# A change to a kernel

A Trainium2 kernel in Tile. Each change is traced through the code before it is run; then its result is given, and at the end why.

## The reference

~~~python
import jax
import jax.numpy as jnp
from jax import lax
import numpy as np
D_MODEL = 2048
BATCH = 1
SEQ = 512
DEPTH = 1
GRID_W = 64
N_MIXERS = 2
N_NA_LAYERS = (DEPTH + N_MIXERS - 1) // N_MIXERS
N_MLA_LAYERS = DEPTH // N_MIXERS
RMS_EPS = 1e-6
NA_HEADS = 16
NA_HEAD_DIM = 128
NA_WIDTH = NA_HEADS * NA_HEAD_DIM
NA_KH_MAX = 8
NA_KW = 16
MLA_HEADS = 16
Q_LORA_RANK = 512
KV_LORA_RANK = 512
QK_NOPE_DIM = 128
QK_ROPE_DIM = 64
QK_HEAD_DIM = QK_NOPE_DIM + QK_ROPE_DIM
V_HEAD_DIM = 128
MLA_WIDTH = MLA_HEADS * V_HEAD_DIM
MLA_IN_DIM = Q_LORA_RANK + KV_LORA_RANK + QK_ROPE_DIM + MLA_WIDTH
ROPE_THETA = 10000.0
Q_BLOCK = 128
kernel_name = "hybrid_na_mla_sandwich_encoder"
def rms_norm(x, g):
    xf = x.astype(jnp.float32)
    y = xf * lax.rsqrt(jnp.mean(xf * xf, axis=-1, keepdims=True) + RMS_EPS)
    return (y * g.astype(jnp.float32)).astype(x.dtype)
def rope_tables(length):
    inv_freq = 1.0 / (ROPE_THETA ** (jnp.arange(0, QK_ROPE_DIM, 2, dtype=jnp.float32) / QK_ROPE_DIM))
    ang = jnp.arange(length, dtype=jnp.float32)[:, None] * inv_freq[None, :]
    return jnp.cos(ang), jnp.sin(ang)
def apply_rope(x, cos, sin):
    xf = x.astype(jnp.float32)
    x1, x2 = xf[..., 0::2], xf[..., 1::2]
    c, s = cos[None, :, None, :], sin[None, :, None, :]
    out = jnp.stack([x1 * c - x2 * s, x1 * s + x2 * c], axis=-1)
    return out.reshape(x.shape).astype(x.dtype)
def neighbourhood_attention(q, k, v, rpb):
    B, L, H, Dh = q.shape
    rows = L // GRID_W
    kh = min(NA_KH_MAX, rows)
    kw = NA_KW
    qg = q.reshape(B, rows, GRID_W, H, Dh)
    kg = k.reshape(B, rows, GRID_W, H, Dh)
    vg = v.reshape(B, rows, GRID_W, H, Dh)
    col = jnp.arange(GRID_W)
    col_start = jnp.clip(col - kw // 2, 0, GRID_W - kw)
    col_idx = col_start[:, None] + jnp.arange(kw)[None, :]
    dc = col_idx - col[:, None] + (kw - 1)
    scale = Dh ** -0.5
    def one_row(r):
        row_start = jnp.clip(r - kh // 2, 0, rows - kh)
        k_rows = lax.dynamic_slice_in_dim(kg, row_start, kh, axis=1)
        v_rows = lax.dynamic_slice_in_dim(vg, row_start, kh, axis=1)
        k_nb = jnp.take(k_rows, col_idx, axis=2)
        v_nb = jnp.take(v_rows, col_idx, axis=2)
        q_r = lax.dynamic_index_in_dim(qg, r, axis=1, keepdims=False)
        s = jnp.einsum('bqhd,bxqyhd->bhqxy', q_r, k_nb).astype(jnp.float32) * scale
        dr = row_start + jnp.arange(kh) - r + (NA_KH_MAX - 1)
        bias = rpb[:, dr[None, :, None], dc[:, None, :]]
        s = s + bias[None].astype(jnp.float32)
        p = jax.nn.softmax(s.reshape(B, H, GRID_W, kh * kw), axis=-1)
        p = p.reshape(B, H, GRID_W, kh, kw).astype(v.dtype)
        return jnp.einsum('bhqxy,bxqyhd->bqhd', p, v_nb)
    out = lax.map(one_row, jnp.arange(rows))
    return jnp.transpose(out, (1, 0, 2, 3, 4)).reshape(B, L, H * Dh)
def dense_attention(q, k, v, scale):
    B, L, H, Dq = q.shape
    Dv = v.shape[-1]
    nb = L // Q_BLOCK
    qb = jnp.transpose(q.reshape(B, nb, Q_BLOCK, H, Dq), (1, 0, 2, 3, 4))
    def one_block(qi):
        s = jnp.einsum('bqhd,bkhd->bhqk', qi, k).astype(jnp.float32) * scale
        p = jax.nn.softmax(s, axis=-1).astype(v.dtype)
        return jnp.einsum('bhqk,bkhd->bqhd', p, v)
    o = lax.map(one_block, qb)
    return jnp.transpose(o, (1, 0, 2, 3, 4)).reshape(B, L, H * Dv)
def na_mixer(h, w_in, rpb):
    B, L, _ = h.shape
    q, k, v, z = jnp.split(h @ w_in, 4, axis=-1)
    shp = (B, L, NA_HEADS, NA_HEAD_DIM)
    o = neighbourhood_attention(q.reshape(shp), k.reshape(shp), v.reshape(shp), rpb)
    return o, z
def mla_mixer(h, w_in, q_norm, w_q_b, kv_norm, w_kv_b):
    B, L, _ = h.shape
    splits = [Q_LORA_RANK, Q_LORA_RANK + KV_LORA_RANK, Q_LORA_RANK + KV_LORA_RANK + QK_ROPE_DIM]
    c_q, c_kv, k_rope, z = jnp.split(h @ w_in, splits, axis=-1)
    q = (rms_norm(c_q, q_norm) @ w_q_b).reshape(B, L, MLA_HEADS, QK_HEAD_DIM)
    kv = (rms_norm(c_kv, kv_norm) @ w_kv_b).reshape(B, L, MLA_HEADS, QK_NOPE_DIM + V_HEAD_DIM)
    cos, sin = rope_tables(L)
    q = jnp.concatenate([q[..., :QK_NOPE_DIM], apply_rope(q[..., QK_NOPE_DIM:], cos, sin)], axis=-1)
    k_r = apply_rope(k_rope[:, :, None, :], cos, sin)
    k = jnp.concatenate([kv[..., :QK_NOPE_DIM],
                         jnp.broadcast_to(k_r, (B, L, MLA_HEADS, QK_ROPE_DIM))], axis=-1)
    v = kv[..., QK_NOPE_DIM:]
    o = dense_attention(q, k, v, QK_HEAD_DIM ** -0.5)
    return o, z
def setup_inputs(seed: int = 0) -> dict:
    key = jax.random.key(seed)
    ks = jax.random.split(key, 13)
    def w(k, shape, fan_in):
        return jax.random.normal(k, shape, jnp.float32) * fan_in ** -0.5
    def gain(k, shape):
        return 1.0 + 0.05 * jax.random.normal(k, shape, jnp.float32)
    return {
        "x": jax.random.normal(ks[0], (BATCH, SEQ, D_MODEL), jnp.float32),
        "norm_pre": gain(ks[1], (DEPTH, D_MODEL)),
        "norm_post": gain(ks[2], (DEPTH, D_MODEL)),
        "na_w_in": w(ks[3], (N_NA_LAYERS, D_MODEL, 4 * NA_WIDTH), D_MODEL),
        "na_rpb": 0.1 * jax.random.normal(ks[4], (N_NA_LAYERS, NA_HEADS, 2 * NA_KH_MAX - 1, 2 * NA_KW - 1), jnp.float32),
        "na_w_out": w(ks[5], (N_NA_LAYERS, NA_WIDTH, D_MODEL), NA_WIDTH),
        "mla_w_in": w(ks[6], (N_MLA_LAYERS, D_MODEL, MLA_IN_DIM), D_MODEL),
        "mla_q_norm": gain(ks[7], (N_MLA_LAYERS, Q_LORA_RANK)),
        "mla_w_q_b": w(ks[8], (N_MLA_LAYERS, Q_LORA_RANK, MLA_HEADS * QK_HEAD_DIM), Q_LORA_RANK),
        "mla_kv_norm": gain(ks[9], (N_MLA_LAYERS, KV_LORA_RANK)),
        "mla_w_kv_b": w(ks[10], (N_MLA_LAYERS, KV_LORA_RANK, MLA_HEADS * (QK_NOPE_DIM + V_HEAD_DIM)), KV_LORA_RANK),
        "mla_w_out": w(ks[11], (N_MLA_LAYERS, MLA_WIDTH, D_MODEL), MLA_WIDTH),
    }
def reference(x, norm_pre, norm_post, na_w_in, na_rpb, na_w_out, mla_w_in, mla_q_norm,
              mla_w_q_b, mla_kv_norm, mla_w_kv_b, mla_w_out):
    for i in range(DEPTH):
        h = rms_norm(x, norm_pre[i])
        j = i // N_MIXERS
        if i % N_MIXERS == 0:
            o, z = na_mixer(h, na_w_in[j], na_rpb[j])
            w_out = na_w_out[j]
        else:
            o, z = mla_mixer(h, mla_w_in[j], mla_q_norm[j], mla_w_q_b[j], mla_kv_norm[j], mla_w_kv_b[j])
            w_out = mla_w_out[j]
        y = (o * jax.nn.silu(z)) @ w_out
        x = x + rms_norm(y, norm_post[i])
    return x
_drawn_inputs = setup_inputs
def setup_inputs(seed=0):
    import zlib
    import numpy as np
    out = dict(_drawn_inputs(seed))
    spreads = {}
    factors = {}
    for name, (base, spread) in spreads.items():
        noise = np.random.default_rng([zlib.crc32(name.encode()), seed]).standard_normal(out[name].shape)
        drawn = base * np.exp(spread * noise) if base else spread * noise
        out[name] = jnp.asarray(drawn.astype(out[name].dtype))
    for name, factor in factors.items():
        out[name] = (out[name] * factor).astype(out[name].dtype)
    return out
~~~

## The kernel

This version passes the check below.

~~~python
from contextlib import ExitStack
import numpy as np
import concourse.bass as bass
import concourse.tile as tile
from concourse import mybir
from concourse._compat import with_exitstack
from concourse.masks import make_identity
F32 = mybir.dt.float32
F32R = mybir.dt.float32r
AF = mybir.ActivationFunctionType
ALU = mybir.AluOpType
P = 128
D = 2048
L = 512
GRID_W = 64
ROWS = L // GRID_W
HEADS = 16
HD = 128
KW = 16
KT = D // P
EPS = 1e-6
SCALE = HD ** -0.5
NEG = -1.0e30
TBL = 48
WARM = 12
SHIFT = P // 2
NSTEP = HEADS // 2
NPASS = 7
KH = KT // 2
SLOTS = NPASS * KH
FIRST = 2 * KT
PLAIN = (0, NSTEP)
SPAN = [FIRST if step in PLAIN else SLOTS for step in range(NSTEP + 2)]
LAST = NSTEP + 1
A11, S1, A12, N2, A22, N4, N3 = range(NPASS)
B11, B12, B21, B22 = range(4)
LATE = (6, 0, 1, 3, 4, 5, 2)
NRAW = 4
AHEAD = 2
class InOrder:
    def __init__(self, tc, engine):
        self.tc, self.engine = tc, engine
    def __getattr__(self, name):
        f = getattr(self.engine, name)
        return lambda *args, **kwargs: self.tc.keep_in_program_order(f(*args, **kwargs))
@with_exitstack
def na_block(ctx: ExitStack, tc: tile.TileContext, xT, x, gpre, gpost, w, rpb, out):
    nc = tc.nc
    sync, dve, act = (InOrder(tc, e) for e in (nc.sync, nc.vector, nc.scalar))
    PSUM = bass.MemoryType.PSUM
    cp = ctx.enter_context(tc.tile_pool(name="cp", bufs=1))
    wp = ctx.enter_context(tc.tile_pool(name="wp", bufs=3))
    ag = ctx.enter_context(tc.tile_pool(name="ag", bufs=1))
    ap = ctx.enter_context(tc.tile_pool(name="ap", bufs=4))
    sp = ctx.enter_context(tc.tile_pool(name="sp", bufs=1))
    pm = ctx.enter_context(tc.tile_pool(name="pm", bufs=1, space=PSUM))
    px = ctx.enter_context(tc.tile_pool(name="px", bufs=2, space=PSUM))
    dp = ctx.enter_context(tc.tile_pool(name="dp", bufs=1, space=bass.MemoryType.DRAM))
    def small(tag, name, dt=F32):
        return ap.tile([P, L], dt, tag=tag, name=name)
    def pair(name):
        return ap.tile([P, 2, L], F32, tag="c", name=name, bufs=6)
    gcol = cp.tile([P, KT], F32, name="gcol")
    nc.scalar.dma_start(gcol, gpre)
    ident = cp.tile([P, P], F32, name="ident")
    make_identity(nc, ident)
    ones = sp.tile([P, P], F32, tag="bm", name="ones")
    nc.vector.memset(ones, 1.0)
    warm = px.tile([P, P], F32, tag="T", name="warm")
    for i in range(WARM):
        nc.tensor.matmul(warm, ones, ones, start=True, stop=True)
    mhalf = cp.tile([P, 4], F32, name="mhalf")
    nc.gpsimd.memset(mhalf, -0.5)
    edge = {}
    for i, zero in ((0, slice(0, 64)), (3, slice(192, 256))):
        edge[i] = cp.tile([P, 256], F32, name=f"edge{i}")
        nc.gpsimd.memset(edge[i][:, zero], 0.0)
    rows = cp.tile([P, 16], F32, name="rows")
    rc, rcy, ms, msy = (rows[:, i : i + 4] for i in range(0, 16, 4))
    part = cp.tile([P, 4, 4], F32, name="part")
    AT = {}
    for k in range(KH):
        for n, ops in enumerate(((A11,), (N4, S1), (A12, A22), (N2, N3))):
            t = ag.tile([P, len(ops), 2, 256], F32R, tag=f"a{k}_{n}", name=f"a{k}_{n}")
            for i, o in enumerate(ops):
                AT[k, o] = (t, i)
    def A(k, o):
        t, i = AT[k, o]
        return t[:, i]
    T = [cp.tile([P, L], F32, name=f"t{k}") for k in range(KH)]
    def load_t(step, q, k):
        (sync if step == 1 and q == B11 else nc.sync).dma_start(T[k], w[step, q, k])
    Z = {}
    wsum = dp.tile([KH, P, L], F32, name="wsum")
    def load_z(k):
        Z[k] = cp.tile([P, L], F32, tag="zw", name=f"zw{k}", bufs=2)
        nc.sync.dma_start(Z[k], w[LAST, B12, k])
    def keep_z(k):
        nc.sync.dma_start(wsum[k], Z.pop(k))
    X = {}
    def load_x(k):
        kk = k % KH
        if k >= KH:
            X[k] = small("v" if kk < 4 else "z", f"x{k}")
        elif kk < 4:
            X[k] = small("qk", f"x{k}")
        else:
            if kk % 2 == 0:
                X["c", kk] = pair(f"x{k}")
            X[k] = X["c", kk - kk % 2][:, kk % 2, :]
        nc.sync.dma_start(X[k], xT[k])
    def split_a(k, src, o, scalar=None, vector=None):
        t, i = AT[k, o]
        src = src.rearrange("p (a b) -> p a b", b=256)
        n = src.shape[1]
        hi, lo = t[:, i : i + n, 0, :], t[:, i : i + n, 1, :]
        (scalar or nc.scalar).copy(hi, src)
        (vector or nc.vector).tensor_tensor(lo, src, hi.bitcast(F32), ALU.subtract)
    def take(k, scalar=None):
        if k < KH:
            split_a(k, X[k][:, 0:256], A11, scalar)
            split_a(k, X[k][:, 256:512], N4, scalar)
        else:
            split_a(k - KH, X[k], A12)
    def take_x(k):
        scalar = act if k < 4 else nc.scalar
        scalar.activation(X[k], X[k], AF.Copy, scale=gcol[:, k : k + 1])
        take(k, scalar)
    def sum_x(k):
        x0, x1 = X[k], X[k + KH]
        h0, h1 = slice(0, 256), slice(256, 512)
        dve.tensor_tensor(x1[:, h1], x0[:, h1], x1[:, h1], ALU.subtract)
        dve.tensor_tensor(x0[:, h1], x0[:, h0], x0[:, h1], ALU.subtract)
        dve.tensor_tensor(x0[:, h0], x0[:, h0], x1[:, h1], ALU.subtract)
        dve.tensor_tensor(x1[:, h0], x1[:, h0], x0[:, h0], ALU.subtract)
    x_v = x.rearrange("(r c) d -> c r d", c=GRID_W)
    out_v = out.rearrange("(r c) d -> c r d", c=GRID_W)
    def square_x(i):
        j, n = divmod(i, 2)
        ns = slice(2 * n * L, 2 * (n + 1) * L)
        t = pair(f"sq{i}")
        if j == 0:
            sync.dma_start(t[0:64], x_v[56:64, :, ns])
            sync.dma_start(t[64:128], x_v[0:8, :, ns])
        else:
            sync.dma_start(t, x_v[16 * j - 8 : 16 * j + 8, :, ns])
        return lambda: act.activation(t, t, AF.Square, accum_out=part[:, j, n : n + 1])
    def rstd():
        nc.vector.reduce_sum(ms, part[:, :, 0:2], axis=mybir.AxisListType.X)
        nc.vector.tensor_scalar(ms, ms, 1.0 / D, EPS, ALU.mult, ALU.add)
        nc.gpsimd.tensor_tensor(rc, ms, mhalf, ALU.pow)
    N = sum(SPAN)
    def base(step):
        return sum(SPAN[:step])
    def where(m):
        step = 0
        while m >= SPAN[step]:
            m -= SPAN[step]
            step += 1
        p, k = divmod(m, KT if step in PLAIN else KH)
        return step, LATE[p] if step == LAST else p, k
    def is_raw(m):
        step, p, _ = where(m)
        return step in PLAIN or p not in ((0, 1, 6) if step == LAST else (0, 6))
    def late_prep(m):
        i, rest = divmod(m - (N - 4 * KH + 1), 3)
        return [N - KH + i] if 0 <= i < KH and not rest else []
    def sum_prep(m):
        m -= base(NSTEP)
        at_m = {6 + 2 * k: [k] for k in range(KH)}
        for k in range(KH):
            at_m.setdefault(22 + 2 * k if k < KH - 2 else 15 + 2 * k, []).append(KH + k)
        return [N + j for j in at_m.get(m, ())]
    raws, at_prep = {}, {}
    preps = [j for m in range(N - KH) for j in [m] + late_prep(m) + sum_prep(m)]
    place = {m: i for i, m in enumerate(preps)}
    seq = [m for m in preps if m >= N or is_raw(m)]
    for i, m in enumerate(seq):
        e = max(place[m] - 6, place[seq[i - NRAW]] if i >= NRAW else 0)
        if i > 2:
            at_prep.setdefault(preps[e], []).append(m)
    def load_raw(m):
        raws[m] = wp.tile([P, L], F32, tag="raw", name=f"raw{m}", bufs=NRAW)
        if m >= N:
            i, k = divmod(m - N, KH)
            nc.sync.dma_start(raws[m], w[LAST, (B11, B22)[i], k])
            return
        step, p, k = where(m)
        if step in PLAIN:
            src = w[step, (B11, B12, B21, B22)[p + 2 * (k // KH)], k % KH]
        else:
            src = w[step, (None, B12, B21, B22, B21, B22, B22)[p], k]
        (nc.scalar if m < 2 else nc.sync).dma_start(raws[m], src)
    W = {}
    def prep(m):
        if m >= N:
            i, k = divmod(m - N, KH)
            t = T[k] if i and k < KH - 2 else Z[k]
            nc.vector.tensor_tensor(t, t, raws.pop(m), ALU.add)
            for r in at_prep.get(m, ()):
                load_raw(r)
            return
        step, p, k = where(m)
        plain = step in PLAIN
        if step == 0 and p == 0:
            take_x(k)
        src = raws.pop(m) if is_raw(m) else Z[k] if (step, p) == (LAST, 6) and k >= KH - 2 else T[k]
        if not plain and p in (1, 3, 4) and (step, p) != (LAST, 1):
            nc.vector.tensor_tensor(T[k], T[k], src, ALU.add)
            src = T[k]
        if m >= N - KH:
            hi, lo = (A(k, o).rearrange("p a b -> p (a b)") for o in (S1, N3))
        else:
            hi, lo = (wp.tile([P, L], F32R, tag=t, name=f"{t}{m}") for t in ("hi", "lo"))
        W[m] = (hi, lo)
        if m == 0:
            nc.vector.tensor_copy(hi, src)
        else:
            (act if m < 4 else nc.scalar).copy(hi, src)
        nc.vector.tensor_tensor(lo, src, hi.bitcast(F32), ALU.subtract)
        if plain:
            if step == 0 and p == 1 and k >= KH:
                load_t(1, B11, k - KH)
        elif p == 4 and step < LAST:
            load_t(step, B12, k)
        elif p == 5 and step < LAST:
            nc.vector.tensor_tensor(T[k], T[k], src, ALU.add)
        elif p == 6 and (step + 1 < NSTEP or step == LAST and k < KH - 2):
            load_t(min(step + 1, LAST), B11, k)
        elif p == 0 and step == LAST:
            nc.sync.dma_start(T[k], wsum[k])
        for r in at_prep.get(m, ()):
            load_raw(r)
    U, C = {}, {}
    def chain(p):
        return "XYXYZYZ"[p]
    def begins(step, p):
        return p in (0, 1, 6 if step == LAST else 4)
    def mm_plain(m):
        step, n, k = where(m)
        if k == 0:
            if n == 0:
                U[n] = [pm.tile([P, L], F32, tag=f"u{j}", name=f"u{step}_0_{j}") for j in range(4)]
            else:
                U[n] = [px.tile([P, L], F32, tag="ST"[j // 2], name=f"u{step}_1_{j}") for j in range(4)]
        hi, lo = W.pop(m)
        kk = k % KH
        a = (A(kk, A11), A(kk, N4)) if k < KH else (A(kk, A12), A(kk, A22))
        ops = [
            (a[j // 2][:, i, j % 2 * P : j % 2 * P + P], w, j, i2)
            for i2, (i, w) in enumerate(((0, hi), (1, hi), (0, lo)))
            for j in range(4)
        ]
        if k == KT - 1:
            ops.sort(key=lambda op: op[2])
        for l, r, j, i in ops:
            nc.tensor.matmul(U[n][j], l, r, start=k == 0 and i == 0, stop=k == KT - 1 and i == 2)
            if step and k == KT - 1 and i == 2:
                finish(n, j, U[n][j], small(("v", "qk")[n], f"y{n}_{j}"))
    def take_first(n, j):
        c = C.setdefault(0, {})
        name = ("11", "12", "21", "22")[n + j // 2 * 2]
        if j % 2 == 0:
            c[name] = pair(f"c{name}_0")
        if n == 0:
            nc.scalar.copy(c[name][:, j % 2, :], U[n][j])
        else:
            nc.scalar.activation(c[name][:, j % 2, :], U[n][j], AF.Copy, scale=rc[:, j : j + 1])
    def mm_seven(m):
        step, p, k = where(m)
        c = chain(p)
        if begins(step, p) and k == 0:
            b = (step + (c == "Y")) % 2
            if step == LAST and c == "X":
                U[c] = [px.tile([P, L], F32, tag="T", name=f"u{step}{c}{s}") for s in range(2)]
            else:
                U[c] = [pm.tile([P, L], F32, tag=f"u{2 * b + s}", name=f"u{step}{c}{s}") for s in range(2)]
        if m >= N - KH:
            s, kk = divmod(2 * k, KH)
            for j in (kk, kk + 1):
                products(N - KH + j, (s,))
            if kk + 2 == KH:
                finish(2, s, U["X"][s], C[LAST]["11"][:, s, :])
                final(s)
        else:
            products(m, (0, 1))
            W.pop(m)
            if k == KH - 1:
                combine(step, p)
    def products(m, halves):
        step, p, k = where(m)
        c = chain(p)
        hi, lo = W[m]
        a = A(k, p)
        ops = [(a[:, i, s * P : (s + 1) * P], w, s, n) for n, (i, w) in enumerate(((0, hi), (1, hi), (0, lo))) for s in halves]
        if k == KH - 1:
            ops.sort(key=lambda op: op[2])
        for l, r, s, n in ops:
            nc.tensor.matmul(
                U[c][s],
                l,
                r,
                start=begins(step, p) and k == 0 and n == 0,
                stop=k == KH - 1 and n == 2,
                skip_group_check=True,
            )
    def combine(step, p):
        u = U[chain(p)]
        c = C.setdefault(step, {})
        if step == LAST:
            combine_last(c, u, p)
        elif p == 0:
            c["12"] = pair(f"s1_{step}")
            for s in range(2):
                nc.scalar.copy(c["12"][:, s, :], u[s])
        elif p == 1:
            c["21"] = pair(f"s5_{step}")
            for s in range(2):
                nc.scalar.copy(c["21"][:, s, :], u[s])
        elif p == 2:
            c["11"] = pair(f"c11_{step}")
            for s in range(2):
                nc.scalar.activation(c["11"][:, s, :], u[s], AF.Copy, scale=rc[:, s : s + 1])
        elif p == 3:
            c["22"] = pair(f"e_{step}")
            for s in range(2):
                nc.vector.tensor_tensor(c["22"][:, s, :], u[s], c["12"][:, s, :], ALU.subtract)
            nc.vector.tensor_tensor(c["21"], c["22"], c["21"], ALU.subtract)
        elif p == 4:
            for s in range(2):
                nc.vector.tensor_tensor(c["22"][:, s, :], u[s], c["22"][:, s, :], ALU.add)
        elif p == 5:
            for s in range(2):
                nc.vector.tensor_tensor(c["12"][:, s, :], u[s], c["12"][:, s, :], ALU.subtract)
            for s in range(2):
                scale_c(c["12"], s, 0)
        else:
            for s in range(2):
                nc.vector.tensor_tensor(c["21"][:, s, :], u[s], c["21"][:, s, :], ALU.subtract)
                nc.vector.tensor_tensor(c["22"][:, s, :], c["22"][:, s, :], u[s], ALU.subtract)
            for s in range(2):
                scale_c(c["21"], s, 2)
            for s in range(2):
                scale_c(c["22"], s, 2)
    def combine_last(c, u, p):
        if p == 6:
            c["22"] = pair("s7")
            for s in range(2):
                nc.scalar.copy(c["22"][:, s, :], u[s])
        elif p == 0:
            c["12"], c["11"] = pair("s1"), pair("c11")
            for s in range(2):
                nc.scalar.copy(c["12"][:, s, :], u[s])
                nc.vector.tensor_tensor(c["22"][:, s, :], u[s], c["22"][:, s, :], ALU.add)
        elif p == 1:
            c["21"] = pair("s5")
            for s in range(2):
                nc.vector.tensor_tensor(c["21"][:, s, :], u[s], c["12"][:, s, :], ALU.add)
        else:
            for key in {3: ("22", "21"), 4: ("21",), 5: ("12",)}[p]:
                for s in range(2):
                    nc.vector.tensor_tensor(c[key][:, s, :], u[s], c[key][:, s, :], ALU.subtract)
            if p == 5:
                for s in range(2):
                    finish(3, s, c["12"][:, s, :])
    def scale_c(t, s, j):
        nc.scalar.activation(t[:, s, :], t[:, s, :], AF.Copy, scale=rc[:, j + s : j + s + 1])
    T_of, q_of, k_of, z_of, v_of, bm_of, s_of, p_of, pt_of, col_of = ({} for _ in range(10))
    graw = dp.tile([HEADS, P, L], F32, name="graw")
    def split_v(pr, half):
        src = C[pr][("12", "22")[half]][:, :, 0:256]
        hi = ap.tile([P, 2, 256], F32R, tag="v", name=f"vh{pr}_{half}")
        lo = ap.tile([P, 2, 256], F32R, tag="v", name=f"vl{pr}_{half}")
        nc.scalar.copy(hi, src)
        nc.vector.tensor_tensor(lo, src, hi.bitcast(F32), ALU.subtract)
        v_of[pr, half] = (hi, lo)
    def turn(h, kind):
        pr, b = divmod(h, 2)
        cols, at = (("12", "22"), 256 + b * P) if kind == "z" else (("11", "21"), 2 * b * P + (kind == "k") * P)
        t = px.tile([P, L], F32, tag="T", name=f"t{kind}{h}")
        for j in range(4):
            src = C[pr][cols[j // 2]][:, j % 2, at : at + P]
            if j:
                dst = t[:, j * P - SHIFT : (j + 1) * P - SHIFT]
            else:
                dst = bass.AP(t.tensor, t.offset + L - SHIFT, [t.ap[0], [SHIFT - L, 2], [1, SHIFT]])
            nc.tensor.transpose(dst, src, ident)
        T_of[h, kind] = t
    def split_q(h):
        t = T_of.pop((h, "q"))
        hi, lo = small("qk", f"q{h}h", F32R), small("qk", f"q{h}l", F32R)
        nc.scalar.activation(hi, t, AF.Copy, scale=SCALE)
        nc.vector.scalar_tensor_tensor(lo, t, SCALE, hi.bitcast(F32), ALU.mult, ALU.subtract)
        q_of[h] = (hi, lo)
    def split(t, name):
        hi, lo = small("qk", f"{name}h", F32R), small("qk", f"{name}l", F32R)
        nc.scalar.copy(hi, t)
        nc.vector.tensor_tensor(lo, t, hi.bitcast(F32), ALU.subtract)
        return hi, lo
    def split_k(h):
        k_of[h] = split(T_of.pop((h, "k")), f"k{h}")
    def gate0(h):
        t = T_of[h, "z"]
        a, m = small("z", f"za{h}"), small("z", f"zm{h}")
        nc.scalar.activation(a, t, AF.Abs)
        nc.scalar.activation(m, t, AF.Relu, scale=-1.0)
        z_of[h] = (a, m)
    def gate1(h):
        a, m = z_of[h]
        nc.scalar.activation(a, a, AF.Tanh, scale=0.5)
        nc.scalar.activation(m, m, AF.Exp, scale=-1.0)
    def gate2(h):
        a, m = z_of[h]
        nc.vector.scalar_tensor_tensor(a, a, 1.0, m, ALU.add, ALU.mult)
        nc.vector.tensor_tensor(m, T_of.pop((h, "z")), a, ALU.mult)
        z_of[h] = m
    def load_bias(h):
        bm_of[h] = sp.tile([P, 3, 256], F32, tag="bm", name=f"bm{h}")
        nc.sync.dma_start(bm_of[h], rpb[h])
    WIN = {0: (0, 64), 1: (64, 256), 2: (192, 0), 3: (256, 192)}
    VALID = {0: (64, 256), 1: (0, 256), 2: (0, 256), 3: (0, 192)}
    def scores(h, a):
        qh, ql = q_of[h]
        kh, kl = k_of[h]
        s = px.tile([P, L], F32, tag="S", name=f"s{h}_{a}")
        for i in ((0, 1), (3, 2))[a]:
            tok, col = WIN[i]
            for n, (l, r) in enumerate(((qh, kh), (qh, kl), (ql, kh))):
                nc.tensor.matmul(
                    s[:, col : col + 256], l[:, i * P : (i + 1) * P], r[:, tok : tok + 256], start=n == 0, stop=n == 2
                )
        s_of[h, a] = s
    def add_bias(h, a):
        if a == 0:
            col = sp.tile([P, 16], F32, tag="col", name=f"col{h}")
            col_of[h] = [col[:, i : i + 4] for i in range(0, 16, 4)]
        mx, _, nm, _ = col_of[h]
        for i in ((0, 1), (3, 2))[a]:
            lo, hi = VALID[i]
            base = 256 * (i % 2)
            p = edge[i] if i in (0, 3) else sp.tile([P, 256], F32, tag=f"p{i}", name=f"p{h}_{i}")
            nc.vector.tensor_tensor_reduce(
                out=p[:, lo:hi],
                in0=s_of[h, a][:, base + lo : base + hi],
                in1=bm_of[h][:, (0, 1, 1, 2)[i], lo:hi],
                op0=ALU.add,
                op1=ALU.max,
                scale=1.0,
                scalar=-3.0e38,
                accum_out=mx[:, i : i + 1],
            )
            p_of[h, i] = p
        c = slice(2 * a, 2 * a + 2)
        nc.vector.tensor_scalar(nm[:, c], mx[:, c], -1.0, None, ALU.mult)
    def exps(h, a):
        _, sm, nm, rs = col_of[h]
        for i in ((0, 1), (3, 2))[a]:
            lo, hi = VALID[i]
            p = p_of[h, i][:, lo:hi]
            nc.scalar.activation(p, p, AF.Exp, bias=nm[:, i : i + 1], accum_out=sm[:, i : i + 1])
        c = slice(2 * a, 2 * a + 2)
        nc.vector.reciprocal(rs[:, c], sm[:, c])
    def norm(h, a):
        rs = col_of[h][3]
        for i in ((0, 1), (3, 2))[a]:
            lo, hi = VALID[i]
            p = p_of[h, i][:, lo:hi]
            nc.scalar.activation(p, p, AF.Copy, scale=rs[:, i : i + 1])
    def turn_p(h, a):
        src = (((0, 0), (3, 1), (0, 1), (1, 0)), ((1, 1), (2, 0), (2, 1), (3, 0)))[a]
        t = px.tile([P, L], F32, tag="T", name=f"pt{h}_{a}")
        for j, (i, half) in enumerate(src):
            nc.tensor.transpose(t[:, j * P : (j + 1) * P], p_of[h, i][:, half * P : (half + 1) * P], ident)
        T_of[h, a] = t
    def split_p(h, a):
        pt_of[h, a] = split(T_of.pop((h, a)), f"pt{h}_{a}")
    def pv(h):
        o = px.tile([P, L], F32, tag="T", name=f"o{h}")
        pr, b = divmod(h, 2)
        first = True
        for j, a, half, dst in (
            (0, 0, 0, bass.AP(o.tensor, o.offset, [o.ap[0], [3 * P, 2], [1, P]])),
            (2, 1, 0, o[:, P : 3 * P]),
            (1, 0, 1, o[:, 0 : 2 * P]),
            (3, 1, 1, o[:, 2 * P : 4 * P]),
        ):
            ph, pl = pt_of[h, a]
            vh, vl = (t[:, j % 2, b * P : (b + 1) * P] for t in v_of[pr, j // 2])
            m = slice(half * 256, half * 256 + 256)
            for n, (l, r) in enumerate(((vh, ph), (vh, pl), (vl, ph))):
                rr = r[:, m]
                if j == 0:
                    rr = rr.rearrange("p (a b) -> p a b", b=P)
                nc.tensor.matmul(dst, l, rr, start=first, stop=(j == 3 and n == 2), skip_group_check=True)
                first = False
        T_of[h, "o"] = o
    def gated(h):
        g = z_of[h]
        nc.vector.scalar_tensor_tensor(g, T_of.pop((h, "o")), 0.5, g, ALU.mult, ALU.mult)
        if h >= HEADS - 2:
            X[h] = g
    def keep_g(h):
        if h < HEADS - 2:
            nc.gpsimd.dma_start(graw[h], z_of[h])
    def fetch_g(h):
        if h < KH:
            X[h] = T[h]
        else:
            if h % 2 == 0:
                X["c", h] = pair(f"gr{h}")
            X[h] = X["c", h - h % 2][:, h % 2, :]
        nc.gpsimd.dma_start(X[h], graw[h])
    beside = {}
    def at(m, f, *args):
        beside.setdefault(m, []).append(lambda: f(*args))
    HEAD = (
        (0, turn, "k"),
        (1, split_k),
        (1, turn, "q"),
        (2, split_q),
        (2, turn, "z"),
        (3, gate0),
        (3, scores, 0),
        (4, gate1),
        (5, scores, 1),
        (5, add_bias, 0),
        (6, gate2),
        (7, exps, 0),
        (8, add_bias, 1),
        (10, exps, 1),
        (12, norm, 0),
        (13, norm, 1),
        (15, turn_p, 0),
        (16, split_p, 0),
        (17, turn_p, 1),
        (18, split_p, 1),
        (20, pv),
        (21, gated),
        (23, keep_g),
    )
    def when(h, c):
        pr, b = divmod(h, 2)
        m = base(pr + 1)
        return m + c + (3, 26)[b] if pr < NSTEP - 1 else m + (2, 8)[b] + c * 3 // 10
    for h in range(HEADS):
        for c, f, *args in HEAD:
            at(when(h, c), f, h, *args)
        late = h in (0, HEADS - 1)
        at(when(h, 0) - (4 if late else 11), load_bias, h)
    for pr in range(NSTEP):
        at(base(pr + 1) - 4 if pr else base(1) + 1, split_v, pr, 0)
        at(base(pr + 1) + 2, split_v, pr, 1)
    def early(c):
        return base(NSTEP) + (c if c >= 0 else 2 * c)
    for h in range(HEADS):
        if h < HEADS - 2:
            at(early(h - 5), fetch_g, h)
            at(early(h - 2), take, h)
        else:
            at(when(h, 23), take, h)
    pending = {}
    def begin(i):
        pending[i] = square_x(i)
    for i in range(8):
        at(10 + 2 * i, begin, i)
        at(15 + 2 * i, lambda i=i: pending.pop(i)())
    at(30, rstd)
    for j in range(4):
        at(KT + 1 + j, take_first, 0, j)
        at(FIRST - 1, lambda j=j: scale_c(C[0][("11", "21")[j // 2]], j % 2, j // 2 * 2))
    for j in range(4):
        at(FIRST - 1, take_first, 1, j)
    for step in PLAIN:
        for k in range(KH):
            at(base(step) + KT - 1 + 2 * k, sum_x, k)
            at(base(step) + KT + 2 * k, lambda k=k: split_a(k, X[k], N2, act, dve))
            if step:
                at(base(step) + KT + 2 * k, load_t, LAST, B12 if k < KH - 2 else B11, k)
            at(base(step) + KT + 1 + 2 * k, lambda k=k: split_a(k, X[k + KH], N4, act, dve))
    ms3 = ms
    yg, xres, gb = {}, {}, {}
    def load_gb(n):
        if n % 2 == 0:
            gb["c", n] = pair(f"gpost{n}")
        gb[n] = gb["c", n - n % 2][:, n % 2, :]
        sync.dma_start(gb[n], gpost[n * L : (n + 1) * L].partition_broadcast(P))
    def finish(n, t, src, dst=None):
        col = slice(t, t + 1)
        y = yg[n, t] = src if dst is None else dst
        rest = px.tile([P, L], F32, tag="S", name=f"ysq{n}_{t}") if n > 1 else dst
        i = n if n < 2 else 5 - n
        def weigh():
            nc.scalar.activation(rest, src, AF.Square, accum_out=part[:, t, i : i + 1])
            nc.vector.tensor_tensor(y, src, gb[n], ALU.mult)
        if n == 1:
            at(base(LAST) + 1 + 2 * (t ^ 2), weigh)
            return
        weigh()
        if i == 2:
            nc.vector.reduce_sum(ms3[:, col], part[:, t, 0:3], axis=mybir.AxisListType.X)
            nc.vector.tensor_scalar(ms3[:, col], ms3[:, col], 1.0 / D, EPS, ALU.mult, ALU.add)
        if i == 3:
            nc.vector.tensor_scalar(msy[:, col], part[:, t, 3:4], 1.0 / D, ms3[:, col], ALU.mult, ALU.add)
            nc.gpsimd.tensor_tensor(rcy[:, col], msy[:, col], mhalf[:, 0:1], ALU.pow)
    def final(t, qs=range(4)):
        col = slice(t, t + 1)
        for q in qs:
            r = xres[t, q]
            nc.vector.scalar_tensor_tensor(r, yg[q, t], rcy[:, col], r, ALU.mult, ALU.add)
            eng = nc.scalar if t == 1 and q % 2 else nc.sync
            eng.dma_start(out_v[16 * t : 16 * t + 16, :, q * L : (q + 1) * L], r)
    def load_res(t, q):
        if t > 1:
            k = 4 * (t - 2) + q
            xres[t, q] = ag.tile([P, L], F32, tag=f"a{k}_0", name=f"xres{t}{q}")
        elif t == 1:
            xres[t, q] = small("z", f"xres{t}{q}")
        else:
            xres[t, q] = T[q]
        sync.dma_start(xres[t, q], x_v[16 * t : 16 * t + 16, :, q * L : (q + 1) * L])
    for k in range(KH):
        at(base(NSTEP) + 1 + 2 * k, load_z, k)
        at(base(NSTEP) + 5 + 2 * k, keep_z, k)
    for k in (KH - 2, KH - 1):
        at(base(NSTEP) + 8 + 2 * k, load_z, k)
    for n in range(4):
        at(base(NSTEP) + 11 + n, load_gb, n)
    for q in range(4):
        at(base(LAST) + 4 + 3 * q, load_res, 1, q)
        at(base(LAST) + 4 * KH + 3 + 2 * q, load_res, 0, q)
    for i in range(KH):
        at(base(LAST) + 2 * KH + 5 * i // 2, load_res, 2 + i // 4, i % 4)
    for s in range(2):
        for n, key in ((2, "21"), (3, "22")):
            at(base(LAST) + (7 - n) * KH + 1 + 2 * s, lambda n=n, key=key, s=s: finish(n, 2 + s, C[LAST][key][:, s, :]))
        for q in range(4):
            at(base(LAST) + 5 * KH + 5 + 2 * s + q // 2, final, 2 + s, (q,))
    for k in range(4):
        load_x(k)
        if k < 3:
            load_raw(k)
    nc.scalar.preload_act_table_set("exp_and_others")
    for m in range(-AHEAD, N):
        if m + AHEAD < N - KH:
            prep(m + AHEAD)
            for j in late_prep(m + AHEAD) + sum_prep(m + AHEAD):
                prep(j)
        if 0 <= m and m + 4 < KT:
            load_x(m + 4)
        if m < 0:
            continue
        (mm_plain if where(m)[0] in PLAIN else mm_seven)(m)
        for f in beside.get(m, ()):
            f()
def _bias(rpb):
    flat = np.pad(rpb[:, ::-1, ::-1], ((0, 0), (0, 0), (8, TBL - 39))).reshape(HEADS, -1)
    c, r, a, b = np.ogrid[0:16, 0:ROWS, 0:32, 0:ROWS]
    rel = flat[:, c + TBL * r + 7 * TBL + 31 - a - TBL * b].reshape(HEADS, P, 256)
    tab = np.full((HEADS, P, 3, 256), NEG, np.float32)
    for typ, i in ((0, 0), (1, 1), (2, 3)):
        for c in range(16):
            col = 16 * i + c
            lo = min(max(col - KW // 2, 0), GRID_W - KW)
            for kc in range(32):
                key = 16 * i - 8 + kc
                if lo <= key < lo + KW and 0 <= key < GRID_W:
                    at = slice(c * ROWS, (c + 1) * ROWS), slice(kc * ROWS, (kc + 1) * ROWS)
                    tab[:, at[0], typ, at[1]] = rel[:, at[0], at[1]]
    return tab
def kernel(x, norm_pre, norm_post, na_w_in, na_rpb, na_w_out, **unused):
    import concourse.bacc as bacc
    from concourse.bass_utils import run_bass_kernel_spmd
    x2 = np.asarray(x).reshape(L, D)
    xT = x2.reshape(ROWS, GRID_W, KT, P).transpose(2, 3, 1, 0).reshape(KT, P, L)
    xT = np.roll(xT, SHIFT, axis=2)
    gpre = np.asarray(norm_pre)[0].reshape(KT, P).T
    w5 = np.asarray(na_w_in)[0].reshape(2, KH, P, 4, NSTEP, 2, HD)
    w = np.empty((NSTEP + 2, 2, 2, KH, P, L), np.float32)
    for half in range(2):
        for side, units in enumerate((((0, 0), (1, 0), (0, 1), (1, 1)), ((2, 0), (2, 1), (3, 0), (3, 1)))):
            for i, (kind, b) in enumerate(units):
                w[:NSTEP, half, side, :, :, i * HD : (i + 1) * HD] = w5[half, :, :, kind, :, b].transpose(2, 0, 1, 3)
    w[NSTEP:] = np.asarray(na_w_out)[0].reshape(2, KH, P, 2, 2, L).transpose(3, 0, 4, 1, 2, 5)
    w = w.reshape(NSTEP + 2, 4, KH, P, L)
    feeds = {
        "xT": xT,
        "x": x2,
        "gpre": gpre,
        "gpost": np.asarray(norm_post)[0],
        "w": w,
        "rpb": _bias(np.asarray(na_rpb)[0]),
    }
    feeds = {k: np.ascontiguousarray(v) for k, v in feeds.items()}
    nc = bacc.Bacc("TRN2", target_bir_lowering=False, num_devices=1)
    aps = {k: nc.dram_tensor(f"in_{k}", v.shape, mybir.dt.from_np(v.dtype), kind="ExternalInput").ap() for k, v in feeds.items()}
    out = nc.dram_tensor("out", (L, D), F32, kind="ExternalOutput").ap()
    with tile.TileContext(nc) as tc:
        na_block(tc, *(aps[k] for k in ("xT", "x", "gpre", "gpost", "w", "rpb")), out)
    r = run_bass_kernel_spmd(nc, [{f"in_{k}": v for k, v in feeds.items()}], core_ids=[0])
    return r.results[0]["out"].reshape(1, L, D)
~~~

## The check

Each version is built for the chip and then run in the instruction-level simulator with its race detector on. The run must end, and the outputs must be finite and agree with the reference within bounds. A version can fail by a data race, a semaphore race, a deadlock, NaN or inf, wrong values, a read of memory that it has not written, or a refusal by the build. The simulator fills memory that was never written with NaN and refuses most reads of bytes that still belong to an earlier tile. Tile gives a tile its slot at its first write; tiles of one tag take their slots in the order in which the code first writes them, while other ready work may be reordered; a deadlock over slots is found when the kernel is built. The race detector takes semaphore waits and drains, with what follows from them, as order. Queue order serves between TensorE's matmuls and transposes, except in the row-tile case below; on another engine it does not order a compute instruction's write after an earlier compute instruction's read, whatever the distance. It also counts as data races, when nothing orders them, two engines on one PSUM bank and 32-partition quadrant, reads included; two matmuls from different row tiles of one tiling mode into one bank and quadrant; and two Pool instructions in which different Q7 cores both read or both write the same 16 partitions, the cores being counted from each operand's start partition. A wait on an engine's compute instruction covers its earlier compute instructions. Most reads of SBUF or PSUM bytes last written under another tensor's name are refused, padding included.

## Change 1, to the kernel above

~~~diff
--- before.py
+++ after.py
@@ -34,7 +34,7 @@
 LAST = NSTEP + 1
 A11, S1, A12, N2, A22, N4, N3 = range(NPASS)
 B11, B12, B21, B22 = range(4)
-LATE = (6, 0, 1, 3, 4, 5, 2)
+LATE = (6, 1, 0, 3, 4, 5, 2)
 NRAW = 4
 AHEAD = 2
 class InOrder:
@@ -161,9 +161,9 @@
         return step, LATE[p] if step == LAST else p, k
     def is_raw(m):
         step, p, _ = where(m)
-        return step in PLAIN or p not in ((0, 1, 6) if step == LAST else (0, 6))
+        return step in PLAIN or (p in (0, 2, 3, 4) if step == LAST else p not in (0, 6))
     def late_prep(m):
-        i, rest = divmod(m - (N - 4 * KH + 1), 3)
+        i, rest = divmod(m - (N - 5 * KH + 1), 3)
         return [N - KH + i] if 0 <= i < KH and not rest else []
     def sum_prep(m):
         m -= base(NSTEP)
@@ -189,7 +189,7 @@
         if step in PLAIN:
             src = w[step, (B11, B12, B21, B22)[p + 2 * (k // KH)], k % KH]
         else:
-            src = w[step, (None, B12, B21, B22, B21, B22, B22)[p], k]
+            src = w[step, (B11, B12, B21, B22, B21, B22)[p], k]
         (nc.scalar if m < 2 else nc.sync).dma_start(raws[m], src)
     W = {}
     def prep(m):
@@ -221,13 +221,13 @@
         if plain:
             if step == 0 and p == 1 and k >= KH:
                 load_t(1, B11, k - KH)
-        elif p == 4 and step < LAST:
-            load_t(step, B12, k)
+        elif p == 4:
+            load_t(step, B22 if step == LAST else B12, k)
         elif p == 5 and step < LAST:
             nc.vector.tensor_tensor(T[k], T[k], src, ALU.add)
-        elif p == 6 and (step + 1 < NSTEP or step == LAST and k < KH - 2):
-            load_t(min(step + 1, LAST), B11, k)
-        elif p == 0 and step == LAST:
+        elif p == 6 and step + 1 < NSTEP:
+            load_t(step + 1, B11, k)
+        elif p == 6 and k < KH - 2:
             nc.sync.dma_start(T[k], wsum[k])
         for r in at_prep.get(m, ()):
             load_raw(r)
@@ -253,6 +253,8 @@
         ]
         if k == KT - 1:
             ops.sort(key=lambda op: op[2])
+        elif step and n == 0 and k == 0:
+            ops.sort(key=lambda op: op[2] > 1)
         for l, r, j, i in ops:
             nc.tensor.matmul(U[n][j], l, r, start=k == 0 and i == 0, stop=k == KT - 1 and i == 2)
             if step and k == KT - 1 and i == 2:
@@ -347,15 +349,16 @@
             c["22"] = pair("s7")
             for s in range(2):
                 nc.scalar.copy(c["22"][:, s, :], u[s])
+        elif p == 1:
+            c["21"] = pair("s5")
+            for s in range(2):
+                nc.scalar.copy(c["21"][:, s, :], u[s])
         elif p == 0:
             c["12"], c["11"] = pair("s1"), pair("c11")
             for s in range(2):
+                for key in ("22", "21"):
+                    nc.vector.tensor_tensor(c[key][:, s, :], u[s], c[key][:, s, :], ALU.add)
                 nc.scalar.copy(c["12"][:, s, :], u[s])
-                nc.vector.tensor_tensor(c["22"][:, s, :], u[s], c["22"][:, s, :], ALU.add)
-        elif p == 1:
-            c["21"] = pair("s5")
-            for s in range(2):
-                nc.vector.tensor_tensor(c["21"][:, s, :], u[s], c["12"][:, s, :], ALU.add)
         else:
             for key in {3: ("22", "21"), 4: ("21",), 5: ("12",)}[p]:
                 for s in range(2):
@@ -575,7 +578,10 @@
             at(base(step) + KT - 1 + 2 * k, sum_x, k)
             at(base(step) + KT + 2 * k, lambda k=k: split_a(k, X[k], N2, act, dve))
             if step:
-                at(base(step) + KT + 2 * k, load_t, LAST, B12 if k < KH - 2 else B11, k)
+                if k < KH - 2:
+                    at(base(step) + KT + 2 * k, load_t, LAST, B12, k)
+                else:
+                    at(base(step) + KT + 2 * k, nc.sync.dma_start, T[k], wsum[k])
             at(base(step) + KT + 1 + 2 * k, lambda k=k: split_a(k, X[k + KH], N4, act, dve))
     ms3 = ms
     yg, xres, gb = {}, {}, {}
@@ -591,7 +597,8 @@
         i = n if n < 2 else 5 - n
         def weigh():
             nc.scalar.activation(rest, src, AF.Square, accum_out=part[:, t, i : i + 1])
-            nc.vector.tensor_tensor(y, src, gb[n], ALU.mult)
+            if i < 3 or t > 1:
+                nc.vector.tensor_tensor(y, src, gb[n], ALU.mult)
         if n == 1:
             at(base(LAST) + 1 + 2 * (t ^ 2), weigh)
             return
@@ -600,8 +607,10 @@
             nc.vector.reduce_sum(ms3[:, col], part[:, t, 0:3], axis=mybir.AxisListType.X)
             nc.vector.tensor_scalar(ms3[:, col], ms3[:, col], 1.0 / D, EPS, ALU.mult, ALU.add)
         if i == 3:
-            nc.vector.tensor_scalar(msy[:, col], part[:, t, 3:4], 1.0 / D, ms3[:, col], ALU.mult, ALU.add)
+            (dve if t < 2 else nc.vector).tensor_scalar(msy[:, col], part[:, t, 3:4], 1.0 / D, ms3[:, col], ALU.mult, ALU.add)
             nc.gpsimd.tensor_tensor(rcy[:, col], msy[:, col], mhalf[:, 0:1], ALU.pow)
+            if t < 2:
+                dve.tensor_tensor(y, src, gb[n], ALU.mult)
     def final(t, qs=range(4)):
         col = slice(t, t + 1)
         for q in qs:
@@ -626,10 +635,10 @@
     for n in range(4):
         at(base(NSTEP) + 11 + n, load_gb, n)
     for q in range(4):
-        at(base(LAST) + 4 + 3 * q, load_res, 1, q)
-        at(base(LAST) + 4 * KH + 3 + 2 * q, load_res, 0, q)
+        at(base(LAST) + 3 + 3 * q, load_res, 1, q)
+        at(base(LAST) + 5 * KH + q, load_res, 0, q)
     for i in range(KH):
-        at(base(LAST) + 2 * KH + 5 * i // 2, load_res, 2 + i // 4, i % 4)
+        at(base(LAST) + 3 * KH + 1 + 2 * i, load_res, 2 + i // 4, i % 4)
     for s in range(2):
         for n, key in ((2, "21"), (3, "22")):
             at(base(LAST) + (7 - n) * KH + 1 + 2 * s, lambda n=n, key=key, s=s: finish(n, 2 + s, C[LAST][key][:, s, :]))
~~~

### Trace

1. Hunks in order.
   - `LATE` becomes (6, 1, 0, 3, 4, 5, 2): the pass order of step LAST=9, with 8 slots per pass.
   - `is_raw`: at LAST, passes 0, 2, 3, 4 use tag `raw` (4 buffers) and 1, 5, 6 do not.
   - `late_prep` starts at N-39 instead of N-31; it writes the S1 and N3 halves of `a{k}_1` and `a{k}_3`.
   - `load_raw`: entry 0 of the source table is now B11.
   - `prep`: after p=4 at LAST, `T[k]` loads B22; after p=6, `T[k]` loads `wsum[k]` for k<6.
   - `mm_plain`: the ops of step 8, n=0, k=0 are sorted so that j=0,1 go first.
   - `combine_last`: p=1 copies and p=0 adds into "22" and "21".
   - Side work of step 8: `T[6]` and `T[7]` load from `wsum`.
   - `finish`: for i=3, t<2 the gain multiply moves to the end, on `dve`.
   - `load_res`: new times for `z`, `T` and `a{k}_0`.

2. Which weight reaches each late pass?
   - Pass 6 reads `T[k]` for k<6. This is B12, loaded at 16+2k of step 8, plus B22 added by `sum_prep` at index 22+2k, which runs at loop slot 20+2k. For k=6,7 it reads Z, reloaded at 20 and 22 and summed at 25 and 27. All hold B12+B22.
   - Pass 1 is not raw, and `(step, p) != (LAST, 1)` skips the add, so it takes `T[k]` = wsum = B11+B12.
   - Pass 0 is raw, B11. `T` is untouched, since its add covers only p in (1, 3, 4).
   - Pass 3 adds raw B22 and pass 4 adds raw B21, so `T` is B11+B12+B22 and then all four.
   - Pass 5 reads `T[k]`, reloaded as B22 after pass 4's split. Pass 2 is raw B21.
   - The old order fed every pass the same matrices, so the products keep their operands.

3. Is `wsum[k]` written before the new reads? `load_z` is at 1+2k, the sum with B11 at loop slot 4+2k, and `keep_z` at 5+2k: slots 17 and 19 for k=6,7. The new reads are at 28 and 30. For k<6 they come at LAST. The argument `wsum[k]` is a view of one DRAM tile, so Tile sees write then read; the Trainium skill's DMA page demands a completion wait there, which Tile's semaphores supply.

4. Does the load into `T[6]` or `T[7]` destroy a live value? In step 8 `X[k]` is `T[k]` through `fetch_g`. `sum_x(k)` runs at 15+2k and `split_a(k, X[k], N2, ...)` at 16+2k, registered ahead of the load in the same slot. `split_a` of N4 reads only `X[k + KH]`. For k=7 this is 29, 30, then the load at 30. Closed by that registration order and the tracked write after read.

5. Loads of `T` at LAST. Pass 4's prep of k runs at loop slot 30+k and then issues B22. Pass 5's prep runs at 38+k and reads it. `load_res` 0 at 40+q overwrites `T[q]`, whose last weight read is at slot 38+q: q=0 at 38 against 40, q=3 at 41 against 43. The old time, slot 35, would have clobbered B22; the moved one does not.

6. Late preps overwrite A(k,S1) and A(k,N3). Pass 6 reads N3 in slots 0..7 and pass 1 reads S1 in 8..15 of LAST. With N = base(LAST)+56, late prep i is attached to prep index 17+3i, which runs at loop slot 15+3i. i=0 writes k=0 at slot 15, after its read at 8. i=7 writes at 36. The prep precedes slot 15's matmuls, but those read k=7. The last one has index 38, below 48, so all eight W entries exist before pass 2.

7. Can `raw` deadlock? `preps` and the main loop both use the order m, late, sum. Each load is placed no earlier than the prep that pops the raw four places back, and `place[seq[i-NRAW]]` is below the user's own place. First writes therefore follow `seq`, four buffers suffice, and no wait runs backwards. `raws.pop` meets exactly the entries of `seq`.

8. Combination algebra. Old: c22 = Z6+X0, c21 = Y1+X0, c12 = X0. New: pass 6 copies Z6, pass 1 copies Y1 into "21", then pass 0 adds X0 to both and copies X0 into "12". The results agree. Passes 3, 4 and 5 are unchanged. `c["21"]` and `c["22"]` both exist by pass 0. The vector adds take one PSUM operand and one SBUF operand, which the Trainium skill's PSUM page permits.

9. PSUM banks and the order of chains. Z takes u2,u3 at slot 0, Y u0,u1 at slot 8, X two `T` banks at slot 16 rather than 8. The older `T` users, `U[1][2]` and `U[1][3]` of step 8, are read by `weigh` at slots 1 and 3, and the head work ended inside step 8. Y's start at slot 8 follows the reads of step 8's n=0 banks. ScalarE and VectorE read one X bank in pass 0; the Trainium skill's PSUM page makes simultaneous reads a collision, but Tile orders same-bank access of two engines.

10. The sort in `mm_plain`: op[2] is j, and the sort is stable, so each bank sees i=0 with `start`, then 1 and 2. Each j owns a bank, so no other group's bits are cleared.

11. Tag `c` has six buffers: gpost0, gpost2, s7, s5, s1, c11. The swap puts s5 before s1; c11 is still written last, in `finish`. The earlier `gr` pairs end with step 8's `sum_x` and `split_a`, slot 31 at the latest. No seventh live tile appears.

12. `finish(2, t<2)`: the square into `rest` gives part[:, t, 3]; then msy, rcy, and last `dve.tensor_tensor(y, src, gb[n], ALU.mult)`. `final` follows it in code and reads y, so y is written first. For n=3, i is 2 and the early multiply stays; for n=2, t>1 it also stays. n=0 and n=1 have i<3. No multiply is lost or doubled. `ms3[:, col]` comes from n=3 at the end of pass 5, in time.

13. `load_res`. t>1 takes `a{k}_0` at 25+2i; A11 is read only in slots 16..23 now, so the new tile waits on finished work. The last load, at 39, precedes `final` at 48. t=1 takes `z` from slot 3; X[14] and X[15] were last split at slot 31 of step 8. For their tiles the in-order `sync` loads wait only on work earlier in code, so no cycle forms.

14. Weighing. The riskiest access is the reuse of `T[k]` in four roles at LAST (sum, wsum, B22, residual), closed by the slots 38+q and 40+q and by Tile's tracking. The A11 reuse is closed by the move to 25+2i. No step found a fault; the forecast is a pass.

Verdict before the run: it passes the check (chance of passing: 90 in 100).

### Result

The version produced NaN or inf.

~~~text
NonfiniteError: wsum_148 has 65536 nan elements, 100%
~~~

## Trying a fix

The message says that 65536 elements of `wsum` are NaN, 100%. That is one 128 x 512 slot, `wsum[k]`, read before anything wrote it; the suffix 148 is likely a generated name. The new branch `elif p == 6 and k < KH - 2:` carries no test of `step`. At step 7, `step + 1 < NSTEP` is 8 < 8, false, so k=0..5 of pass 6 fall through to it. Those preps run at slots base(8)-10 to base(8)-5, while `keep_z(0)` first writes `wsum[0]` at base(8)+5. Step 3 of the trace wrongly put these reads only at `LAST`. A repair must confine the load to `LAST`; writing `wsum` earlier would serve no reader, since step 8 overwrites `T[k]`. The sibling branch `elif p == 4:` selects its source by step and is sound.

~~~diff
--- before.py
+++ after.py
@@ -228,5 +228,5 @@
         elif p == 6 and step + 1 < NSTEP:
             load_t(step + 1, B11, k)
-        elif p == 6 and k < KH - 2:
+        elif p == 6 and step == LAST and k < KH - 2:
             nc.sync.dma_start(T[k], wsum[k])
         for r in at_prep.get(m, ()):
~~~

With the test, step 7 issues no load after pass 6, as before the change, and the six loads remain at `LAST`, where `keep_z` has written every slot by base(8)+19. The two loads in step 8 come at slots 28 and 30, after slots 17 and 19. The patch adds no tile and no access. What remains is a second fault in the reordered passes or the reuse of `T` that this one hid; the recount found none, so a pass is likely. Chance of passing: 90 in 100.

The patched version passed the check.

The run confirms that the `step == LAST` test removes the NaN read; the patched version was not run on a chip. It cures the fault, gives up no part of the change and adds no ordering. The reason in the try, "since step 8 overwrites `T[k]`", is true but does not suffice: `take` reads `T[0]` and `T[1]` already in step 7. For k = 0 to 4, `fetch_g` refills `T[k]` within step 7, ahead of those reads, and only the refill of k = 5 falls to step 8.

## Why change 1 failed

By the check, unwritten memory is NaN, so a load must follow its source's first write. Before the change, `step + 1 < NSTEP or step == LAST and k < KH - 2` kept step 7 out.

By the code, a chip's results would likely survive (not run): `fetch_g` refills each `T[k]` from `graw` after its stray load, nothing reads `T[k]` between, and Tile orders the two writes.

The trace in hindsight. Step 1 left the gap. It described the hunk as "after p=6, `T[k]` loads `wsum[k]` for k<6", and did not ask at which steps the line `elif p == 6 and k < KH - 2:` is reached. Step 3 then asked the right question, whether `wsum[k]` is written before the new reads, but read a step test into a line that has none: "For k<6 they come at LAST".

Evaluating the chain of arms for step 7 and k = 0 would have shown it. The removed line paired `k < KH - 2` with `step == LAST`, which the diff printed.

Step 5's account of `T` also began at LAST, so it missed the extra writes to `T[0]` to `T[5]` late in step 7. Step 14's claim that no step found a fault rests on these omissions.

To carry over. When a compound condition is split into `elif` arms, evaluate each arm at every boundary value of the loop variable, here steps 7, 8 and 9, and check that every buffer the reached arm reads has been written by then.
